# A change to a kernel

A Trainium2 kernel in Tile. Each change is traced through the code before it is run; then its result is given, and at the end why.

## The reference

~~~python
import math
import jax, jax.numpy as jnp
from jax import lax
import numpy as np
D_MODEL = 1024
BATCH = 1
SEQ = 2048
DEPTH = 2
N_MEM = 256
BLOCK_Q = 128
MIX_WIDTH = D_MODEL
MEM_WIDTH = D_MODEL // 4
MAIN_WIDTH = MIX_WIDTH - MEM_WIDTH
MEM_HEADS = 4
MEM_DIM = MEM_WIDTH // MEM_HEADS
MLA_V = 64
MLA_HEADS = MAIN_WIDTH // MLA_V
MLA_NOPE = 64
MLA_ROPE = 32
MLA_QK = MLA_NOPE + MLA_ROPE
Q_LORA = 384
KV_LORA = 256
ROPE_THETA = 10000.0
MAX_POS_OFFSET = 4096
FOX_DIM = 64
FOX_HEADS = MAIN_WIDTH // FOX_DIM
EPS = 1e-6
N_A = (DEPTH + 1) // 2
N_B = DEPTH // 2
A_IN = Q_LORA + KV_LORA + MLA_ROPE + MEM_WIDTH + MIX_WIDTH
B_IN = 3 * MAIN_WIDTH + FOX_HEADS + MEM_WIDTH + MIX_WIDTH
kernel_name = "hybrid_mla_fox_memory_trunk"
def rms_norm(x, g):
    xf = x.astype(jnp.float32)
    y = xf * lax.rsqrt(jnp.mean(xf * xf, axis=-1, keepdims=True) + EPS)
    return (y * g.astype(jnp.float32)).astype(x.dtype)
def split_cols(a, sizes):
    idx = np.cumsum(sizes)[:-1].tolist()
    return jnp.split(a, idx, axis=-1)
def rope(x, pos):
    half = x.shape[-1] // 2
    inv = ROPE_THETA ** (-jnp.arange(half, dtype=jnp.float32) / half)
    ang = pos.astype(jnp.float32)[..., None] * inv
    if x.ndim == 4:
        ang = ang[:, :, None, :]
    cos, sin = jnp.cos(ang), jnp.sin(ang)
    x1 = x[..., :half].astype(jnp.float32)
    x2 = x[..., half:].astype(jnp.float32)
    return jnp.concatenate([x1 * cos - x2 * sin, x2 * cos + x1 * sin], axis=-1).astype(x.dtype)
def causal_block_attention(q, k, v, scale, log_f_cum=None):
    B, S, H, Dk = q.shape
    nb = S // BLOCK_Q
    qb = q.reshape(B, nb, BLOCK_Q, H, Dk).swapaxes(0, 1)
    blk = jnp.arange(nb)
    key_pos = jnp.arange(S)
    if log_f_cum is not None:
        f_t = log_f_cum.transpose(0, 2, 1)
        fb = jnp.moveaxis(f_t.reshape(B, H, nb, BLOCK_Q), 2, 0)
        xs = (blk, qb, fb)
    else:
        xs = (blk, qb)
    def one_block(args):
        i, q_i = args[0], args[1]
        s = jnp.einsum('bqhd,bkhd->bhqk', q_i, k,
                       preferred_element_type=jnp.float32) * scale
        if log_f_cum is not None:
            s = s + (args[2][..., None].astype(jnp.float32) - f_t[:, :, None, :].astype(jnp.float32))
        q_pos = i * BLOCK_Q + jnp.arange(BLOCK_Q)
        mask = key_pos[None, :] <= q_pos[:, None]
        s = jnp.where(mask, s, -jnp.inf)
        p = jax.nn.softmax(s, axis=-1)
        return jnp.einsum('bhqk,bkhd->bqhd', p.astype(v.dtype), v)
    out = lax.map(one_block, xs)
    return out.swapaxes(0, 1).reshape(B, S, H, v.shape[-1])
def memory_attention(q, k, v):
    s = jnp.einsum('bshd,bmhd->bhsm', q, k,
                   preferred_element_type=jnp.float32) * (MEM_DIM ** -0.5)
    p = jax.nn.softmax(s, axis=-1)
    return jnp.einsum('bhsm,bmhd->bshd', p.astype(v.dtype), v)
def mla_mixer(c_q, c_kv, k_r, pos, q_norm, kv_norm, w_q_up, w_kv_up):
    B, S, _ = c_q.shape
    q = (rms_norm(c_q, q_norm) @ w_q_up).reshape(B, S, MLA_HEADS, MLA_QK)
    q_nope, q_rope = q[..., :MLA_NOPE], rope(q[..., MLA_NOPE:], pos)
    kv = (rms_norm(c_kv, kv_norm) @ w_kv_up).reshape(B, S, MLA_HEADS, MLA_NOPE + MLA_V)
    k_nope, v = kv[..., :MLA_NOPE], kv[..., MLA_NOPE:]
    k_rope = jnp.broadcast_to(rope(k_r, pos)[:, :, None, :], (B, S, MLA_HEADS, MLA_ROPE))
    qf = jnp.concatenate([q_nope, q_rope], axis=-1)
    kf = jnp.concatenate([k_nope, k_rope], axis=-1)
    out = causal_block_attention(qf, kf, v, MLA_QK ** -0.5)
    return out.reshape(B, S, MAIN_WIDTH)
def fox_mixer(q, k, v, f_logit, b_f):
    B, S, _ = q.shape
    log_f = jax.nn.log_sigmoid(f_logit.astype(jnp.float32) + b_f.astype(jnp.float32))
    log_f_cum = jnp.cumsum(log_f, axis=1)
    qh = q.reshape(B, S, FOX_HEADS, FOX_DIM)
    kh = k.reshape(B, S, FOX_HEADS, FOX_DIM)
    vh = v.reshape(B, S, FOX_HEADS, FOX_DIM)
    out = causal_block_attention(qh, kh, vh, FOX_DIM ** -0.5, log_f_cum)
    return out.reshape(B, S, MAIN_WIDTH)
def setup_inputs(seed: int = 0) -> dict:
    key = jax.random.key(seed)
    ks = jax.random.split(key, 16)
    f32 = jnp.float32
    def nrm(k, shape, fan_in):
        return jax.random.normal(k, shape, f32) * (fan_in ** -0.5)
    def gain(k, shape):
        return 1.0 + 0.01 * jax.random.normal(k, shape, f32)
    x = jax.random.normal(ks[0], (BATCH, SEQ, D_MODEL), f32)
    mem = jax.random.normal(ks[1], (BATCH, N_MEM, D_MODEL), f32)
    positions = (jax.random.randint(ks[2], (BATCH, 1), 0, MAX_POS_OFFSET, dtype=jnp.int32)
                 + jnp.arange(SEQ, dtype=jnp.int32)[None, :])
    return {
        "x": x,
        "mem": mem,
        "positions": positions,
        "norm_pre": gain(ks[3], (DEPTH, D_MODEL)),
        "norm_post": gain(ks[4], (DEPTH, D_MODEL)),
        "mem_norm": gain(ks[5], (D_MODEL,)),
        "w_mem_kv": nrm(ks[6], (DEPTH, D_MODEL, 2 * MEM_WIDTH), D_MODEL),
        "w_out": nrm(ks[7], (DEPTH, MIX_WIDTH, D_MODEL), MIX_WIDTH),
        "w_in_a": nrm(ks[8], (N_A, D_MODEL, A_IN), D_MODEL),
        "q_norm_a": gain(ks[9], (N_A, Q_LORA)),
        "kv_norm_a": gain(ks[10], (N_A, KV_LORA)),
        "w_q_up_a": nrm(ks[11], (N_A, Q_LORA, MLA_HEADS * MLA_QK), Q_LORA),
        "w_kv_up_a": nrm(ks[12], (N_A, KV_LORA, MLA_HEADS * (MLA_NOPE + MLA_V)), KV_LORA),
        "w_in_b": nrm(ks[13], (N_B, D_MODEL, B_IN), D_MODEL),
        "b_f": jax.random.uniform(ks[14], (N_B, FOX_HEADS), f32, 1.0, 4.0),
    }
def reference(x, mem, positions, norm_pre, norm_post, mem_norm, w_mem_kv, w_out,
              w_in_a, q_norm_a, kv_norm_a, w_q_up_a, w_kv_up_a, w_in_b, b_f):
    B, S, _ = x.shape
    M = mem.shape[1]
    mem_n = rms_norm(mem, mem_norm)
    h = x
    for i in range(DEPTH):
        j = i // 2
        hn = rms_norm(h, norm_pre[i])
        mkv = (mem_n @ w_mem_kv[i]).reshape(M, 2, MEM_HEADS, MEM_DIM) if False else \
            (mem_n @ w_mem_kv[i]).reshape(B, M, 2, MEM_HEADS, MEM_DIM)
        k_m, v_m = mkv[:, :, 0], mkv[:, :, 1]
        if i % 2 == 0:
            proj = hn @ w_in_a[j]
            c_q, c_kv, k_r, q_m, gate = split_cols(
                proj, [Q_LORA, KV_LORA, MLA_ROPE, MEM_WIDTH, MIX_WIDTH])
            main = mla_mixer(c_q, c_kv, k_r, positions, q_norm_a[j], kv_norm_a[j],
                             w_q_up_a[j], w_kv_up_a[j])
        else:
            proj = hn @ w_in_b[j]
            q, k, v, f_logit, q_m, gate = split_cols(
                proj, [MAIN_WIDTH, MAIN_WIDTH, MAIN_WIDTH, FOX_HEADS, MEM_WIDTH, MIX_WIDTH])
            main = fox_mixer(q, k, v, f_logit, b_f[j])
        mem_out = memory_attention(q_m.reshape(B, S, MEM_HEADS, MEM_DIM), k_m, v_m)
        y = jnp.concatenate([main, mem_out.reshape(B, S, MEM_WIDTH)], axis=-1) * jax.nn.silu(gate)
        h = h + rms_norm(y @ w_out[i], norm_post[i])
    return h
_drawn_inputs = setup_inputs
def setup_inputs(seed=0):
    import zlib
    import numpy as np
    out = dict(_drawn_inputs(seed))
    spreads = {}
    factors = {'norm_pre': 3.072,
     'norm_post': 5.169,
     'mem_norm': 6.571,
     'q_norm_a': 7.62,
     'kv_norm_a': 4.515}
    for name, (base, spread) in spreads.items():
        noise = np.random.default_rng([zlib.crc32(name.encode()), seed]).standard_normal(out[name].shape)
        drawn = base * np.exp(spread * noise) if base else spread * noise
        out[name] = __import__('jax').numpy.asarray(drawn.astype(out[name].dtype))
    for name, factor in factors.items():
        out[name] = (out[name] * factor).astype(out[name].dtype)
    return out
~~~

## The kernel

This version passes the check below. Parts that the changes do not touch are left out, as marked.

~~~python
import math
from contextlib import ExitStack
import numpy as np
import concourse.bass as bass
import concourse.tile as tile
from concourse import mybir
from concourse._compat import with_exitstack
F32 = mybir.dt.float32
F32R = mybir.dt.float32r
F16 = mybir.dt.float16
BF16 = mybir.dt.bfloat16
I32 = mybir.dt.int32
# ... lines 13 to 17 left out
P = 128
D = 1024
S = 2048
NT = S // P
KC = D // P
WC = 264
VW = 260
G = 512
NG = S // G
HEADS = 12
DH = 64
# ... lines 29 to 31 left out
QK = NOPE + ROPE
# ... lines 33 to 38 left out
NR = 4
FB = NR + 2 * NG
EPS = 1e-6
THETA = 10000.0
LEAD = {0: 5.0, 1: 5.0}
BATCH = 2
AHEAD = 5
# ... lines 46 to 53 stand in the diff
ROW_AFTER = 1024
NMS = AHEAD + 2
VALUES_AFTER = 3 * 1024
LOGP = 8.0 * math.log(2.0)
NEG = -1.0e30
SLOTS = {**{f"A{k}": 16384 for k in range(9)}, **{f"R{k}": 8448 for k in range(5)}, "S": 8192, "G": 3168, "Q": 4224}
A_CQ, A_CKV, A_KR, A_QM, A_GATE = 0, 384, 640, 672, 928
B_Q, B_K, B_V, B_F, B_QM, B_GATE = 0, 768, 1536, 2304, 2316, 2572
# ... lines 62 to 64 left out
def view(mem, at, shape, dtype, name):
    v = mem[0:shape[0], at:at + words(shape, dtype)]
    if dtype != mem.dtype:
# ... lines 68 to 72 left out
class Box:
# ... lines 74 to 76 left out
    def tile(self, shape, dtype, name=None, tag=None, bufs=None):
        tag = tag or name
        if tag not in self.tags:
            n = -(-words(shape, dtype) // 8) * 8
            at = []
            for _ in range(bufs or self.bufs):
                f = next((f for f in self.free if f[0].shape[1] - f[1] >= n), None)
                assert f is not None, (name, 4 * n, [4 * (f[0].shape[1] - f[1]) for f in self.free])
                at.append((f[0], f[1]))
                f[1] += n
            self.tags[tag] = [at, 0]
        t = self.tags[tag]
        t[1] += 1
        mem, at = t[0][(t[1] - 1) % len(t[0])]
        return view(mem, at, shape, dtype, name)
class Ring:
    def __init__(self, K, *slots):
        self.K, self.slots, self.w, self.k = K, slots[:-1], [], 0
        self.raw = K.box(slots[-1], bufs=2)
    def pair(self):
        k = self.k % 2
        self.k += 1
        if k == len(self.w):
            self.w.append(tuple(self.K.box(x, r=True).tile([P, KC, WC], F32R, name=n)
# ... lines 101 to 104 left out
        self.K, self.b = K, {}
    def tile(self, shape, dtype, name, tag=None, bufs=None):
        s = "S" if dtype == F32R else "G"
        if s not in self.b:
            self.b[s] = self.K.box(s, r=s == "S", bufs=2 if s == "S" else 3)
        return self.b[s].tile(shape, dtype, name="pst" if s == "S" else "gst")
class Turn:
    def __init__(self, *tiles):
        self.tiles, self.k = list(tiles), 0
    def next(self):
        self.k += 1
        return self.tiles[(self.k - 1) % len(self.tiles)]
    def keep(self, n):
        m = len(self.tiles)
        order = [(self.k + j) % m for j in range(m)]
        self.tiles = [self.tiles[j] for j in order if j < n]
        self.k = 0
class Later:
    def __init__(self, place):
        self.place, self.t = place, None
    def get(self):
        if self.t is None:
            self.t = self.place()
        return self.t
class Banks:
    def __init__(self, mem, *banks):
        self.mem, self.banks, self.k = mem, banks, 0
    def tile(self, shape, dtype, name=None, tag=None):
        self.k += 1
        return view(self.mem, self.banks[(self.k - 1) % len(self.banks)] * G, shape, dtype, name)
class BankRing:
    def __init__(self, mem, first, n):
        self.mem, self.first, self.n, self.at = mem, first, n, 0
    def tile(self, shape, dtype, name=None, tag=None):
        k = -(-words(shape, dtype) // G)
        if self.at + k > self.n:
            self.at = 0
        b = self.first + self.at
        self.at = (self.at + k) % self.n
        return view(self.mem, b * G, shape, dtype, name)
class Trunk:
# ... lines 146 to 200 left out
    def constants(self, ctx):
# ... lines 202 to 208 left out
        nc.gpsimd.affine_select(out=idf, in_=idf, compare_op=ALU.not_equal, fill=1.0, base=0,
                                pattern=[[-1, P]], channel_multiplier=1)
# ... lines 211 to 216 left out
        nc.gpsimd.affine_select(out=mkq, in_=mkq, compare_op=ALU.is_ge, fill=NEG, base=0,
                                pattern=[[1, P]], channel_multiplier=-1)
# ... lines 219 to 221 left out
        for base in (DH, QK):
            b = slice(base, base + 32)
            for sign in (1, -1):
                nc.gpsimd.affine_select(out=self.spread[b], in_=self.spread[b], compare_op=ALU.is_ge, fill=0.0, base=0,
                                        pattern=[[-sign, NR]], channel_multiplier=sign)
# ... lines 227 to 237 left out
        dp = ctx.enter_context(tc.tile_pool(name="scratch", bufs=1, space=DRAM))
# ... lines 239 to 243 left out
        self.qbs = [dp.tile([P, 2, S], F32, name=f"qbs{c}") for c in range(6)]
# ... lines 245 to 259 left out
    def box(self, *slots, r=False, bufs=1):
        return Box(self.pool, *slots, r=r, bufs=bufs)
# ... lines 262 to 264 left out
        return tuple(self.box(x, r=True).tile([P, KC, G], F32R, name="h" + n) for x, n in ((a, "h"), (b, "l")))
    def bcast_row(self, tile_, row_ap):
        self.nc.sync.dma_start(out=tile_, in_=row_ap.partition_broadcast(tile_.shape[0]))
    def norm_t(self, x, out, junk, sp, pp, gain, hi_out, lo_out, rb=None):
# ... lines 269 to 277 left out
        for half in range(2):
            hs = slice(half * 4, half * 4 + 4)
# ... lines 280 to 285 left out
    def prologue(self, pt, npt, src, gain, hn, g, HN, xs=None):
# ... lines 287 to 357 left out
    def rope_k(self, tp, pp, stp, g):
        nc = self.nc
        ts = slice(4 * g, 4 * g + 4)
# ... lines 361 to 382 left out
    def split_chunk(self, ring, raw, hi="pool", lo="dve"):
        n = raw[0].shape[-1]
        wh, wl = ring.pair()
        for half, w in enumerate(raw):
            hs = slice(half * KC // 2, (half + 1) * KC // 2)
# ... lines 388 to 399 left out
    def sink_split(self, stp, ps, m, dst, n=G, scale=1.0):
        st = stp.tile([P, 2, G], F32R, name="pst", tag="pst", bufs=2)
        sh, sl = st[0:m, 0, 0:n], st[0:m, 1, 0:n]
# ... lines 403 to 437 left out
    def chunks_in_turn(self, ring, jobs, split):
        raw = {}
        W = {}
# ... lines 441 to 448 left out
    def proj_a(self):
# ... lines 450 to 478 left out
        A, B = cols((0, 2 * P)), cols((2 * P, 3 * P), (A_QM, A_QM + P))
        am, bm = ((0, P, latent(0)), (P, P, latent(1))), ((0, P, latent(2)), (P, P, self.split(self.qms[0][0])))
        box = {}
# ... lines 482 to 495 left out
        def src(t):
            return i["x"][0, t * P:(t + 1) * P, :]
        gain = []
        def pgain():
            if not gain:
                gain.append(pt.tile([P, D], F32, name="pgain", bufs=1))
                self.bcast_row(gain[0], i["norm_pre"][0])
            return gain[0]
        first = self.box("A4")
# ... lines 505 to 526 left out
        for k, (_, run) in enumerate(jobs[:-2]):
            prep(k + 1)
            if k == 1:
                kt = self.box("Q")
# ... lines 531 to 547 left out
    def mem_norm(self, npt):
        nc, i = self.nc, self.i
        mp, xp, gp = self.box("A8", r=True), self.box("Q"), self.box("G")
        mh = mp.tile([P, KC, NMEM], F32R, name="mh")
        ml = mp.tile([P, KC, NMEM], F32R, name="ml")
        for t in range(NMEM // P):
# ... lines 554 to 559 left out
            gain = [lambda n=n: part(n) for n in range(0, D, G)]
# ... lines 561 to 563 left out
    def mem_k(self, env, l, wt, mem):
        stp, pp, _ = env
# ... lines 566 to 569 left out
    def mem_v(self, env, l, wt, mem, npt):
        stp, pp, _ = env
# ... lines 572 to 578 left out
    def up_start(self, pp):
        nc, i = self.nc, self.i
        B = {}
        def box(name, r=False):
            if name not in B:
                B[name] = self.box(name, r=r)
            return B[name]
        def part(name, c):
            n = 384 if name == "qr" else 768
            slot = dict(kn="A1", kv="A2", qn=("A3", "A3", "A4"), qr=("A3", "A5", "A7"))[name]
            b = box(slot if isinstance(slot, str) else slot[c], True)
            return tuple(b.tile([P, n], F32R, name=f"w{name}{x}{c}") for x in "hl")
        W = dict(kn=[], kv=[], qn=[], qr=[])
# ... lines 592 to 601 left out
        def tables(g, pp):
            ts = slice(4 * g, 4 * g + 4)
            rq = self.rtok[:, 0, ts][:, :, None, None].to_broadcast([P, 4, 8, HR])
            out = []
            for nm, j in (("rk", 1), ("rq", 0), ("c", None), ("s", None)):
                if j is None:
                    t = box("A0").tile([P, 4, 8, HR], F32, name="ux")
# ... lines 609 to 611 left out
                for k in range(4):
                    src = t[:, k].rearrange("p a b -> p (a b)") if j is None else \
# ... lines 614 to 631 left out
                w = box("A0").tile([P, HEADS * (NOPE + DH)], F32, name="uw", bufs=2).rearrange("p (h d) -> p h d", h=HEADS)
# ... lines 633 to 639 left out
            w = box("A0").tile([P, HEADS * (NOPE + DH)], F32, name="uw")[:, 0:HEADS * QK].rearrange("p (h d) -> p h d", h=HEADS)
# ... lines 641 to 651 left out
    def up_a(self):
        nc, i = self.nc, self.i
        W, cur, ahead, box = (self.up[k] for k in ("W", "cur", "ahead", "box"))
        stp, s2p, vp = self.box("A6", bufs=3), box("A7", True), self.box("S", bufs=2)
        pp, pv = self.banks(2, 3, 4, 5, 6, 7), self.banks(0, 1)
        raw = [box("A0").tile([P, HEADS * (NOPE + DH)], F32, name="uw")[:, 0:2 * G] for _ in range(2)]
        own = [s2p.tile([P, 2, G], F32R, name=f"us{k}") for k in range(3)]
        s2s = Turn(*own, *(x.bitcast(F32R).rearrange("p (a n) -> p a n", a=2) for x in raw))
        for g in range(NG):
            sl = slice(g * G, (g + 1) * G)
# ... lines 662 to 734 left out
    def proj_b(self, hn0):
# ... lines 736 to 762 left out
        (A, am), (B, bm) = (self.two(w, B_K + 2 * c * P, self.kbs[2 * c:2 * c + 2]) for c in range(2))
# ... lines 764 to 767 left out
        last = [self.two(w, b + 4 * P, d[4:6]) for b, d in ((B_K, self.kbs), (B_Q, self.qbs))]
# ... lines 769 to 782 left out
        for k, (_, run) in enumerate(jobs[:-2]):
# ... lines 784 to 829 left out
    def forget(self, tp, tb, fpp, fl):
# ... lines 831 to 849 left out
        nc.gpsimd.affine_select(out=tri, in_=tri, compare_op=ALU.is_ge, fill=0.0, base=0,
                                pattern=[[1, P]], channel_multiplier=-1)
# ... lines 852 to 861 left out
        nc.vector.tensor_copy(one, self.ones[0:HEADS, 0:1].to_broadcast([HEADS, G]))
        for b in range(NG):
            sl = slice(b * G, (b + 1) * G)
            for r in range(NR):
                nc.gpsimd.dma_start(out=self.fr[:, r, sl], in_=one)
            for g in range(NG):
                d = tb.tile([HEADS, G], F32, name="fd", tag="fd")
                nc.vector.tensor_scalar(d, F[:, sl], F[:, g * G:g * G + 1], -math.sqrt(DH), op0=ALU.subtract, op1=ALU.mult)
# ... lines 870 to 873 left out
                nc.gpsimd.dma_start(out=self.fr[:, NR + 2 * g, sl], in_=dh)
                nc.gpsimd.dma_start(out=self.fr[:, NR + 1 + 2 * g, sl], in_=dl)
    def load_r(self, dst, src):
        self.nc.sync.dma_start(out=dst.bitcast(F32), in_=src)
    def att_start(self, l):
        nc, B = self.nc, self.box
        if l == 0:
            km, ph, pl, pa, pb, sp, qq = B("R1", r=True), B("R2"), B("R3"), B("R4"), B("A0"), B("Q"), B("A8", r=True)
            pfs, vmp, vrp, nrp, ymp, qqs = (pa, pb, pb), sp, pa, pa, pb, (qq,) * 4
        else:
            km, ph, pa, ymp, qq = B("A4", r=True), B("A5"), B("A7"), B("A1"), B("R4", r=True)
            pl, pfs, vmp, vrp, nrp, sp, qqs = ph, (pa,) * 3, ymp, ymp, pa, pa, (km, km, qq, qq)
# ... lines 886 to 888 left out
        ap["ph"] = Turn(*(ph.tile([P, 2 * G], F16, name=f"ph{k}") for k in range(4)))
        ap["pl"] = Turn(*(pl.tile([P, 2 * G], F16, name=f"pl{k}") for k in range(4)))
        ap["pf"] = Turn(*(b.tile([P, 2 * G], F32, name=f"pf{k}") for k, b in enumerate(pfs)))
        ap["qq"] = Turn(*(Later(lambda b=b, k=k: b.tile([P, 2, G], F32R, name=f"qq{k}")) for k, b in enumerate(qqs)))
        ap["ymp"], ap["sp"] = ymp, sp
        ap["ym"] = Turn(*(ymp.tile([P, 4, 2 * DH], F32, name=f"ym{k}") for k in range(4)))
        ap["vrm"] = Turn(vrp.tile([P, MEMH * NMEM // P, DH], F32, name="vrm"))
        ap["pm"], ap["ps"], ap["pv"] = self.banks(2, 3), self.banks(5, 6), self.banks(0)
        self.l, self.yt = l, {}
        self.k_ones("m")
        self.v_ones("m")
# ... lines 900 to 909 stand in the diff
        if row is not None:
            for b in range(0, row.shape[-1], G):
                at = DH if j == "m" else QK
                self.hi("pool", row[:, b:b + G], self.ones[at:at + NR, 0:1].to_broadcast([NR, G]))
    def v_ones(self, j):
        self.nc.gpsimd.memset(self.v_t[j][:, :, 2 * DH:VC + 1], 1.0)
    def kv_place(self, j, k, v):
        self.k_t[j] = k.tile([P, 2, S], F32R, name="k" + j)
        self.v_t[j] = v.tile([P, NT, VC + 1], F16, name="v" + j)
        self.k_ones(j)
        if self.l == 0:
            self.v_ones(j)
    def att_head(self):
        l, B = self.l, self.box
        self.v0 = B("A2" if l == 0 else "A8")
        self.kv_place("0", B("A1" if l == 0 else "A2", r=True), self.v0)
        if l == 0:
            self.ap["vr"] = Turn(self.v0.tile([P, NT, 2 * DH], F32, name="vraw"))
# ... lines 928 to 947 stand in the diff
        if l:
            fewer = (10, 0.6, lambda: [ap[x].keep(5) for x in ("ph", "pl")])
# ... lines 950 to 971 stand in the diff
        boxes = {}
        def later(slot, shape, k):
            def place():
                if slot not in boxes:
                    boxes[slot] = B(slot, r=True)
                return boxes[slot].tile(shape, F32R, name=f"q{slot}{k}")
# ... lines 978 to 981 left out
            early, mid = few + [later("A7", q2, k) for k in range(4)], few
            late = few + [later("R1", q2, k) for k in range(2)]
        else:
            early, mid = few + [later(x, q2, k) for x in ("R2", "R3") for k in range(2)], ap["qa"].tiles
            late = mid + [later("A4", q1, k) for k in range(4)]
        free = max([k for k, u in enumerate(units) if u.kind == "mem"], default=0) + AHEAD + 2
# ... lines 988 to 994 stand in the diff
        wb = {}
        def tiles(c):
            if slots[c] not in wb:
                wb[slots[c]] = B(slots[c], r=True)
            W[c] = tuple(wb[slots[c]].tile([P, D], F32R, name=f"ow{x}{c}") for x in "hl")
# ... lines 1000 to 1009 left out
        def w_load(c):
            tiles(c)
            for k in range(2):
                self.load_r(W[c][k], self.ws[c, k])
# ... lines 1014 to 1020 left out
        with self.tc.manual_schedule(engines=order):
            run_units(heads, units, extra, fewer)
    def out_proj(self, l, resid, dst):
        nc, i, W, B = self.nc, self.i, self.W, self.box
        if l == 0:
            hn0 = self.hn0 = self.hn_tiles("A3", "A0")
# ... lines 1027 to 1038 stand in the diff
            nc.sync.dma_start(out=gt, in_=self.gs[l][t * P:(t + 1) * P, :])
            nc.sync.dma_start(out=yt, in_=self.ys[l][t * P:(t + 1) * P, :])
# ... lines 1041 to 1047 stand in the diff
                    nc.tensor.transpose(pt[:, j, :], gt[:, c * P:(c + 1) * P], self.idf)
                zh = zb.tile([P, 4, P], F32R, name="ozh", bufs=4)
                zl = zb.tile([P, 4, P], F32R, name="ozl", bufs=4)
                self.hi("act", zh, pt)
                self.lo("dve", zl, pt, zh)
# ... lines 1053 to 1058 stand in the diff
                nxt = z_prep(t + 1)
            ps = po.tile([P, D], F32, name="ops", tag="ops")
            last = l == 1 and t == NT - 1
            halves = (slice(0, G), slice(G, D))
            h = xp.tile([P, D], F32, name="oh")
            nc.sync.dma_start(out=h, in_=resid(t))
            o = xp.tile([P, D], F32, name="oo", bufs=2)
            ssq = sp.tile([P, 2], F32, name="ossq", bufs=3)
            for cols in ([[x] for x in halves] if last else [halves]):
                for c in range(KC):
                    zh, zl = (x[:, c % 4, :] for x in zs[c // 4])
                    wh, wl = W[c]
                    for j, (a, b) in enumerate(((zh, wh), (zh, wl), (zl, wh))):
# ... lines 1072 to 1074 left out
                if last:
                    ns = cols[0]
                    n = ns.start // G
                    o2 = xp.tile([P, D], F32, name="oo", bufs=2) if n == 0 else o2
                    nc.scalar.activation(o[:, ns], ps[:, ns], AF.Square, accum_out=ssq[:, n:n + 1])
                    nc.vector.tensor_tensor(out=o2[:, ns], in0=ps[:, ns], in1=gain[:, ns], op=ALU.mult)
            if last:
# ... lines 1082 to 1084 left out
            r = self.rstd(sp, ssq[:, 0:1], D, 1, bufs=3)
            if last:
                for eng, ns in zip((nc.scalar, nc.sync), halves):
                    nc.vector.scalar_tensor_tensor(out=o2[:, ns], in0=o2[:, ns], scalar=r, in1=h[:, ns], op0=ALU.mult, op1=ALU.add)
                    eng.dma_start(out=dst(t)[:, ns], in_=o2[:, ns])
                continue
            nc.vector.scalar_tensor_tensor(out=o, in0=ps, scalar=r, in1=gain, op0=ALU.mult, op1=ALU.mult)
            nc.vector.tensor_tensor(out=o, in0=o, in1=h, op=ALU.add)
            nc.scalar.dma_start(out=dst(t), in_=o)
            if l == 0 and t < 4:
                xn = self.xbox.tile([P, D], F32, name="nx", bufs=3)
                ts = slice(t * P, (t + 1) * P)
# ... lines 1097 to 1103 stand in the diff
    pend = []
    def rows(u):
        for f, _ in u.max_closures():
            f()
        u.nm_row()
    def ends(m):
        while len(pend) > m:
            o, s, box, _ = pend.pop(0)
# ... lines 1112 to 1126 stand in the diff
        ends(1)
    ends(0)
def run_units(heads, objs, extra=(), fewer=None):
    K = heads[0].K
# ... lines 1131 to 1136 stand in the diff
            cols += c
            if late and cols >= ROW_AFTER:
                maxq.append(late.pop())
        maxq.append((u, o.nm, 0))
# ... lines 1141 to 1146 stand in the diff
    width = [0] * n
    for u, s, w in steps:
        width[u] += w
    rate = sum(need) / sum(width)
    span, t, acc, lead = {}, 0.0, 0.0, 0.0
    for u, o in enumerate(objs):
# ... lines 1153 to 1156 left out
        span[o.hd.idx] = (span.get(o.hd.idx, (t0, 0))[0], t)
    lead += ROW_AFTER + 3 * 2 * G
    aux = []
    for hd in heads[1:]:
        a, b = span[hd.idx - 1]
        for fr, f, first in hd.prep():
            aux.append((a + fr * (b - a), hd.idx if first else 97, f))
    for h, fr, f in extra:
        a, b = span[h + 1]
        aux.append((a + fr * (b - a), 99, f))
    if fewer:
        h, fr, f = fewer
        aux.append((span[h + 1][0] + fr * (span[h + 1][1] - span[h + 1][0]), 98, f))
    aux.sort(key=lambda x: (x[0], x[1]))
    st = dict(k=0, done=0, dma=0)
    def run_aux(t, head=-1):
        rest = []
        for x in aux:
            if x[0] <= t or x[1] <= head:
                x[2]()
            else:
                rest.append(x)
        aux[:] = rest
    def fits(u, main):
        return u < n and all(objs[v].q is not objs[u].q for v in range(main, u))
    def q_ahead(upto, main):
        while st["dma"] <= upto and fits(st["dma"], main):
            objs[st["dma"]].q_dma()
            st["dma"] += 1
    def advance(main, target):
# ... lines 1187 to 1193 stand in the diff
                break
            run_aux(-10.0, objs[u].hd.idx)
            todo.append(f)
            st["done"] += c
            st["k"] += 1
        return todo
# ... lines 1200 to 1203 left out
    def values(i, done=False):
        while pend:
            o = pend[0][1]
            own = [x for x in pend if x[1] is o][:BATCH]
            ready = len(own) == BATCH or own[-1][4]
            later = sum(steps[j][2] for j in range(own[-1][0] + 1, i + 1))
            if not ready or not (done or later >= VALUES_AFTER or i + 1 - own[0][0] >= len(K.ap["ph"].tiles)):
# ... lines 1211 to 1213 left out
            if own[-1][4]:
                ends.append(o)
            del pend[:len(own)]
    t = 0
    box = None
    q_ahead(1, 0)
    run_aux(-1.0)
# ... lines 1221 to 1226 stand in the diff
            todo.pop(0)()
        m = len(todo) // 2
        for f in todo[:m]:
# ... lines 1230 to 1239 stand in the diff
        box = (o, box)
        values(i)
        t += w
    box[0].flow_lo(box[1])
    values(len(steps) - 1, True)
    close()
class Head:
    def __init__(self, K, l, kind, h):
        self.K, self.l, self.kind, self.h = K, l, kind, h
        self.idx = 0 if kind == "mem" else h + 1
        self.vsc = K.vscale[l + 2 * (kind == "mem")]
    def prep(self):
        K, nc, l, h, ap = self.K, self.K.nc, self.l, self.h, self.K.ap
        kind = self.kind
        r = slice((h % 2) * DH, (h % 2) * DH + DH)
        n = NT if kind != "mem" else MEMH * NMEM // P
        w = n * P
        sl = "m" if kind == "mem" else str(h % 2)
        kt, vt = K.k_t[sl], K.v_t[sl]
        s = self
        def k_dma(c):
            if kind == "mla":
                K.load_r(kt[0:NOPE, :, c], K.ks[h // 2][r, :, c])
                if h < 2:
                    K.load_r(kt[NOPE:QK, :, c], K.krs[:, :, c])
                return
            src = K.kbs[h // 2][r] if kind == "fox" else K.kms[l].rearrange("p a m n -> p a (m n)")
            K.load_r(kt[0:DH, :, c], src[:, 0:1, c].to_broadcast([DH, 2, c.stop - c.start]))
            K.load_r(kt[DH:P, 0, c], src[:, 1, c])
        def v_dma(a, b):
            if kind == "mem":
# ... lines 1271 to 1278 left out
        def k_const():
            if kind == "fox":
                K.load_r(kt[DH:DH + FB, 1], K.fr[h].bitcast(F32))
        def v_load(a, b):
            nc.sync.dma_start(out=vt[:, a:b], in_=K.vsp[h, :, a:b])
        def v_raw(a, b):
            return s.v[:, a:b] if kind == "mem" else K.v_pair[:, a:b, (h % 2) * DH:(h % 2 + 1) * DH]
# ... lines 1286 to 1289 left out
        self.kt, self.vt = (kt[:, 0], kt[:, 1]), vt
        if kind == "mem":
            return [(0, f, False) for f in (lambda: v_dma(0, n), lambda: k_dma(slice(0, w)), lambda: v_hi(0, n), lambda: v_lo(0, n))]
        out = [(0.04, k_const, True)]
        for k in range(NG):
            t = n // NG
            ab = (k * t, k * t + t)
            if kind == "fox":
                out.append((k if h < 1 else 0.3 + 0.1 * k, lambda ab=ab: v_load(*ab), False))
            else:
                for at, f in ((0.18 + 0.03 * k, v_dma), (0.4 + 0.08 * k, v_hi), (0.46 + 0.08 * k, v_lo)):
                    out.append((k if h < 1 else at, lambda f=f, ab=ab: f(*ab), False))
            out.append((k if h < 1 else 0.05 + 0.1 * k, lambda k=k: k_dma(slice(k * G, k * G + G)), True))
        out.sort(key=lambda x: x[0])
        return out
class Unit:
    def __init__(self, K, l, hd, h, g):
        self.K, self.l, self.hd, self.h, self.g = K, l, hd, h, g
        self.kind = hd.kind
# ... lines 1309 to 1332 stand in the diff
        if self.kind == "mla":
            K.load_r(qq[0:NOPE], K.qs[h // 2][r, :, sl])
            K.load_r(qq[NOPE:QK], K.qrs[h, :, :, :, sl])
            self.nmrow, self.at = qh[QK:QK + NR], QK
            self.passes = [((ka, QK + NR), (qh, QK + NR)), ((kb, QK), (qh, QK)), ((ka, QK), (ql, QK))]
            self.mx_ops = ((qh, QK), (ka, QK))
        else:
            src = K.qms[l][h // 2][r, :, sl]
            K.load_r(qq[0:DH], src)
            K.load_r(qh[DH:P], src[:, 0])
            self.nmrow, self.at = ql[DH:DH + NR], DH
            self.passes = [((ka, P), (qh, P)), ((kb, DH + NR), (ql, DH + NR))]
            self.mx_ops = ((qh, DH), (kb, DH))
    def max_closures(self):
        K, nc, g = self.K, self.K.nc, self.g
        ap = K.ap
        out = []
        def start():
            self.nms = 4 * (K.nmk % NMS)
            K.nmk += 1
            self.nmv = K.nmw[:, P + self.nms:P + self.nms + 4]
        def reduce(to, ps, negate):
            nc.vector.tensor_reduce(out=to, in_=ps, axis=AX.X, op=ALU.max, negate=negate)
        if not self.causal:
            w = self.nk * P
            for t in range(0, 4, G // w):
                def f(t=t):
                    (q, qr), (k, kr) = self.mx_ops
                    if t == 0:
                        start()
                    ps = ap["pm"].tile([P, G // w, w], F32, name="pm", tag="pm")
                    for j in range(G // w):
                        nc.tensor.matmul(ps[:, j], lhsT=q[0:qr, (t + j) * P:(t + j + 1) * P], rhs=k[0:kr, self.k0 * P:self.k0 * P + w],
                                         start=True, stop=True)
                    reduce(self.nmv[:, t:t + G // w], ps, True)
                out.append((f, G))
            return out
        self.nchunk = g + 1
        for t in range(4):
            nk = (4 * g + t + 1) * P
            for c in range(self.nchunk):
                def f(t=t, nk=nk, c=c):
                    (q, qr), (k, kr) = self.mx_ops
                    if t == 0 and c == 0:
                        start()
                        self.mx = K.sm.tile([P, 4, NG], F32, name="mx", tag="mx", bufs=AHEAD + 2)
                    x = c * G
                    w = min(G, nk - x)
                    ps = ap["pm"].tile([P, w], F32, name="pm", tag="pm")
                    nc.tensor.matmul(ps, lhsT=q[0:qr, t * P:(t + 1) * P], rhs=k[0:kr, x:x + w], start=True, stop=True)
                    to = self.mx[:, t, c:c + 1]
                    if x + w == nk:
                        nc.vector.tensor_tensor_reduce(out=ap["mj"].next()[:, 0:w], in0=ps, in1=K.mqk[:, G - w:G], scale=1.0,
                                                       scalar=-3.0e38, op0=ALU.add, op1=ALU.max, accum_out=to)
                    else:
                        reduce(to, ps, False)
                out.append((f, min(G, nk - c * G)))
        return out
    def nm(self):
        if not self.causal:
            return
        self.K.nc.vector.tensor_reduce(out=self.nmv, in_=self.mx[:, :, 0:self.nchunk], axis=AX.X, op=ALU.max, negate=True)
    def nm_row(self):
        K, nc = self.K, self.K.nc
        at, end = self.at, self.at + NR
        ps = K.ap["pm"].tile([end, P], F32, name="pn", tag="pm")
        a = P - at + self.nms
        nc.tensor.matmul(ps, lhsT=K.nmw[:, a:a + end], rhs=K.idr, start=True, stop=True)
        nc.vector.tensor_tensor(out=self.nmrow.rearrange("r (t q) -> r t q", t=NR),
                                in0=ps[at:end, None, :].to_broadcast([NR, NR, P]), in1=K.spread[at:end, :, None].to_broadcast([NR, NR, P]), op=ALU.mult)
        self.has_row = True
    def steps(self):
        g = self.g
        steps = []
        if self.causal:
            for j in range(0, 4 * g, 2):
                steps.append([(j, 0, 0, G, False), (j + 1, G, 0, G, False)])
            d = 4 * g
            steps.append([(d, 0, 0, G, True), (d + 1, G, P, G - P, True), (d + 3, 2 * G - P, 3 * P, P, True)])
            steps.append([(d + 2, 0, 2 * P, 2 * P, True)])
        else:
            steps.append([(0, 0, 0, G, False), (1, G, 0, G, False)])
        self.pv = None
        self.first = True
        return steps
    def main_closures(self):
        out = []
        steps = self.steps()
        for j, s in enumerate(steps):
# ... lines 1422 to 1424 left out
                if any(b[4] for b in s):
                    for half in range(0, w, G):
                        self.s_bank(s, half, box)
            def f(pend, s=s, w=w, box=box, last=j == len(steps) - 1):
                for half in range(0, w, G):
                    self.s_half(s, half, box)
# ... lines 1431 to 1437 stand in the diff
        pf, ph, pl = (ap[x].next() for x in ("pf", "ph", "pl"))
        box.update(pf=pf, ph=ph, pl=pl)
        for half in range(0, w, G):
            self.s_bank(blocks, half, box, ps[:, half:half + G])
# ... lines 1442 to 1452 stand in the diff
        if half in box:
            return box[half]
        if ps is None:
            ps = K.ap["ps"].tile([P, G], F32, name="ps", tag="ps")
        box[half] = ps
        o = [b[1] - half for b in blocks if b[4] and half <= b[1] < half + G]
        if len(o) == 1:
            nc.tensor.matmul(ps[:, o[0]:o[0] + P], lhsT=K.idb, rhs=K.mkq, start=True, stop=False, skip_group_check=True)
        elif o:
            n = (o[1] - o[0]) // P
            out = ps[:, o[0]:o[1] + P].rearrange("p (b c) -> p b c", c=P)[:, 0:n + 1:n]
            nc.tensor.matmul(out, lhsT=K.idb, rhs=K.mkq[:, None, :].to_broadcast([P, 2, P]), start=True, stop=False,
                             skip_group_check=True)
        return ps
    def s_half(self, blocks, half, box):
        K, nc = self.K, self.K.nc
# ... lines 1469 to 1474 left out
        w = max(b[1] + b[3] for b in blocks)
        ps = self.s_bank(blocks, half, box)
        self.s_logits(blocks, half, ps)
# ... lines 1478 to 1486 left out
    def s_logits(self, blocks, half, ps):
        nc = self.K.nc
        masked = any(b[4] for b in blocks)
        for kt, off, q0, bw, diag in blocks:
            if not half <= off < half + G:
                continue
            o = off - half
            n = len(self.passes)
            for i, ((k, kr), (q, qr)) in enumerate(self.passes):
                nc.tensor.matmul(ps[:, o:o + bw], lhsT=k[0:kr, (self.k0 + kt) * P:(self.k0 + kt + 1) * P],
                                 rhs=q[0:qr, q0:q0 + bw], start=i == 0 and not masked, stop=i == n - 1, skip_group_check=masked)
    def pv_steps(self, steps):
        K, nc = self.K, self.K.nc
# ... lines 1500 to 1502 left out
        todo = [(b, box["pl"], ((DH, DH + 1),)) for s, box in steps[::-1] for b in s]
        todo += [(b, box["ph"], ((DH, DH + 1), (0, DH))) for s, box in steps for b in s]
        for (kt, off, q0, w, diag), p, parts in todo:
# ... lines 1506 to 1513 left out
        K, nc, g, h = self.K, self.K.nc, self.g, self.h
# ... lines 1515 to 1528 left out
    K = Trunk(tc, ins, out)
# ... lines 1530 to 1551 left out
    for _ in gen:
# ... lines 1553 to 1569 left out
~~~

## The check

Each version is built for the chip and then run in the instruction-level simulator with its race detector on. The run must end, and the outputs must be finite and agree with the reference within bounds. A version can fail by a data race, a semaphore race, a deadlock, NaN or inf, wrong values, a read of memory that it has not written, or a refusal by the build. The simulator fills memory that was never written with NaN and refuses most reads of bytes that still belong to an earlier tile. Tile gives a tile its slot at its first write; tiles of one tag take their slots in the order in which the code first writes them, while other ready work may be reordered; a deadlock over slots is found when the kernel is built. The race detector takes semaphore waits and drains, with what follows from them, as order. Queue order serves between TensorE's matmuls and transposes, except in the row-tile case below; on another engine it does not order a compute instruction's write after an earlier compute instruction's read, whatever the distance. It also counts as data races, when nothing orders them, two engines on one PSUM bank and 32-partition quadrant, reads included; two matmuls from different row tiles of one tiling mode into one bank and quadrant; and two Pool instructions in which different Q7 cores both read or both write the same 16 partitions, the cores being counted from each operand's start partition. A wait on an engine's compute instruction covers its earlier compute instructions. Most reads of SBUF or PSUM bytes last written under another tensor's name are refused, padding included.

## Change 1, to the kernel above

~~~diff
--- before.py
+++ after.py
@@ -46,8 +46,10 @@
 MORE_Q = 6
 PV_AHEAD = 120
 EARLY_AHEAD = 1500
+ROWS_AHEAD = 600
 MEM_EARLY = {0: 6, 1: 8}
-MEM_FIRST = {0: 4, 1: 4}
+MEM_READY = {0: 2, 1: 2}
+MEM_FIRST = {0: 4, 1: 2}
 MEM_AFTER = {0: (2, 3), 1: (1, 3)}
 POOL_SHARE = {"mla": 0.45, "fox": 0.75, "mem": 0.5}
 RUNUP = 1.7
@@ -900,10 +902,11 @@
         mem = self.mem_head = Head(self, l, "mem", 0)
         self.mem_units = [Unit(self, l, mem, h, g) for h in range(MEMH) for g in range(NG)]
         first = [self.mem_units.pop(0) for _ in range(MEM_EARLY[l])]
-        for u in first:
+        ready = self.mem_units[:MEM_READY[l]]
+        for u in first + ready:
             u.q = ap["qq"].next()
         with self.tc.high_priority(offset=EARLY_AHEAD):
-            run_early(mem, first)
+            run_early(mem, first, ready)
     def k_ones(self, j):
         k = self.k_t[j]
         row = k[DH:DH + NR, 1] if j == "m" else k[QK:QK + NR, 0] if self.l == 0 else None
@@ -928,20 +931,46 @@
         self.head0 = Head(self, l, "mla" if l == 0 else "fox", 0)
         for _, f, _ in self.head0.prep():
             f()
+        self.ready = {}
+        if l == 0:
+            return
+        self.max_mask(self.ap["sp"], self.ap["sp"])
+        self.qb_t = {}
+        self.qb_place("A6", 0)
+        with self.tc.high_priority(offset=ROWS_AHEAD):
+            for g in range(NG):
+                u = self.ready[g] = Unit(self, l, self.head0, 0, g)
+                u.q_row()
+                for f, _ in u.max_closures():
+                    f()
+                u.nm()
+                u.nm_row()
+    def max_mask(self, mb, jb):
+        mqk = self.mqk = mb.tile([P, G], BF16, name="mqk")
+        self.ap["mj"] = Turn(jb.tile([P, G], BF16, name="mj"))
+        self.nc.gpsimd.memset(mqk, 0.0)
+        self.nc.gpsimd.affine_select(out=mqk[:, G - P:G], in_=mqk[:, G - P:G], compare_op=ALU.is_ge, fill=NEG, base=0,
+                                     pattern=[[-1, P]], channel_multiplier=1)
+    def qb_place(self, slot, odd):
+        nb = DH + FB
+        box = self.box(slot, r=True)
+        for g in range(NG):
+            t = self.qb_t[g + NG * odd] = box.tile([nb, 2, G], F32R, name=f"qb{g}")
+            ind = self.v0.tile([FB, G], F32, name="ind")
+            self.nc.gpsimd.memset(ind, 1.0)
+            for lo_b, hi_b in ((-(NR + 2 * g), 0), (0, NR + 1 + 2 * g)):
+                self.nc.gpsimd.affine_select(out=ind, in_=ind, compare_op=ALU.is_ge, fill=0.0, base=lo_b + hi_b,
+                                             pattern=[[0, G]], channel_multiplier=1 if lo_b else -1)
+            self.nc.vector.tensor_copy(t[DH:nb], ind[:, None, :].to_broadcast([nb - DH, 2, G]))
     def attention(self):
         nc, l, ap, B = self.nc, self.l, self.ap, self.box
-        nb = DH + FB
         v0, yb = self.v0, B("A6" if l == 0 else "R0")
         ap["y"] = Turn(*(yb.tile([P, 4, 2 * DH], F32, name=f"y{k}") for k in range(4)))
-        self.kv_place("1", B("A3" if l == 0 else "A6", r=True), yb if l == 0 else B("Q"))
+        self.kv_place("1", B("A3" if l == 0 else "A0", r=True), yb if l == 0 else B("Q"))
         ap["pm"], ap["ps"], ap["pv"] = self.banks(1, 2, 3), BankRing(self.psum, 4, 4), self.banks(0)
         gb, fewer = B("G"), None
-        mb, jb = (v0, yb) if l == 0 else (ap["sp"],) * 2
-        mqk = self.mqk = mb.tile([P, G], BF16, name="mqk")
-        ap["mj"] = Turn(jb.tile([P, G], BF16, name="mj"))
-        nc.gpsimd.memset(mqk, 0.0)
-        nc.gpsimd.affine_select(out=mqk[:, G - P:G], in_=mqk[:, G - P:G], compare_op=ALU.is_ge, fill=NEG, base=0,
-                                pattern=[[-1, P]], channel_multiplier=1)
+        if l == 0:
+            self.max_mask(v0, yb)
         more = (v0, yb, gb, ap["sp"]) if l == 0 else (ap["ymp"], gb, v0, v0)
         for k, b in enumerate(more):
             ap[("ph", "pl")[k % 2]].tiles.append(b.tile([P, 2 * G], F16, name=f"more{k}"))
@@ -950,22 +979,13 @@
         if l:
             qa = B("R1", r=True)
             ap["qa"] = Turn(*(Later(lambda k=k: qa.tile([P, G], F32R, name=f"qa{k}")) for k in range(4)))
-            qb = B("A3", r=True), B("A0", r=True)
-            self.qb_t = [qb[j // NG].tile([nb, 2, G], F32R, name=f"qb{j}") for j in range(2 * NG)]
-            for g in range(NG):
-                ind = v0.tile([FB, G], F32, name="ind")
-                nc.gpsimd.memset(ind, 1.0)
-                for lo_b, hi_b in ((-(NR + 2 * g), 0), (0, NR + 1 + 2 * g)):
-                    nc.gpsimd.affine_select(out=ind, in_=ind, compare_op=ALU.is_ge, fill=0.0, base=lo_b + hi_b,
-                                            pattern=[[0, G]], channel_multiplier=1 if lo_b else -1)
-                for j in (g, g + NG):
-                    nc.vector.tensor_copy(self.qb_t[j][DH:nb], ind[:, None, :].to_broadcast([nb - DH, 2, G]))
+            self.qb_place("A3", 1)
         heads = [self.head0] + [Head(self, l, "mla" if l == 0 else "fox", h) for h in range(1, HEADS)]
         mu = self.mem_units
         units = [mu.pop(0) for _ in range(min(MEM_FIRST[l], len(mu)))]
         for h, hd in enumerate(heads):
             for g in range(NG):
-                units.append(Unit(self, l, hd, hd.h, g))
+                units.append(self.ready[g] if h == 0 and self.ready else Unit(self, l, hd, hd.h, g))
                 if g in MEM_AFTER[l] and mu:
                     units.append(mu.pop(0))
         units += mu
@@ -988,7 +1008,7 @@
         used = {}
         for k, u in enumerate(units):
             ts = early if u.kind == "mem" or l == 0 and u.hd.idx < MORE_Q else late if k > free else mid
-            u.q = min(ts, key=lambda q: used.get(q, -1))
+            u.q = u.q or min(ts, key=lambda q: used.get(q, -1))
             used[u.q] = k
         W = self.W = {}
         slots = ("A4", "A4", "A5", "A5", "A7", "A7", "R0", "S") if l == 0 else ("R2", "R3", "R4", "S", "A2", "A2", "A8", "A8")
@@ -1027,12 +1047,6 @@
         zb, gb, xp = (B("A1", r=True), B("A2"), B("A8")) if l == 0 else (B("A1", r=True), B("A3"), B("A4"))
         sp = self.sm
         pt_, po, npt = self.banks(2, 3), self.banks(4, 6), self.banks(0, 1)
-        gain = xp.tile([P, D], F32, name="ogain")
-        self.bcast_row(gain, i["norm_post"][l])
-        if l == 0:
-            self.xbox = B("A6")
-            gpre = self.gpre = self.xbox.tile([P, D], F32, name="ogpre")
-            self.bcast_row(gpre, i["norm_pre"][1])
         def z_prep(t):
             gt = gb.tile([P, D], F32, name="ogt", bufs=2)
             yt = gb.tile([P, D], F32, name="oyt", bufs=2)
@@ -1041,7 +1055,7 @@
             zs = []
             for half in range(2):
                 hs = slice(half * 4 * P, half * 4 * P + 4 * P)
-                nc.gpsimd.tensor_tensor(out=gt[:, hs], in0=gt[:, hs], in1=yt[:, hs], op=ALU.mult)
+                (nc.vector if t < 2 else nc.gpsimd).tensor_tensor(out=gt[:, hs], in0=gt[:, hs], in1=yt[:, hs], op=ALU.mult)
                 pt = pt_.tile([P, 4, P], F32, name="opt", tag="opt")
                 for j in range(4):
                     c = half * 4 + j
@@ -1053,6 +1067,12 @@
                 zs.append((zh, zl))
             return zs
         nxt = z_prep(0)
+        gain = xp.tile([P, D], F32, name="ogain")
+        self.bcast_row(gain, i["norm_post"][l])
+        if l == 0:
+            self.xbox = B("A6")
+            gpre = self.gpre = self.xbox.tile([P, D], F32, name="ogpre")
+            self.bcast_row(gpre, i["norm_pre"][1])
         for t in range(NT):
             zs = nxt
             if t + 1 < NT:
@@ -1097,7 +1117,7 @@
                 self.norm_t(o, xn, xn, sp, npt, gpre, hn0[0][:, :, ts], hn0[1][:, :, ts], rb=3)
             if t == NT - 4:
                 yield
-def run_early(mem, objs):
+def run_early(mem, objs, ready):
     K = mem.K
     for _, f, _ in mem.prep():
         f()
@@ -1112,15 +1132,16 @@
             with K.tc.high_priority(offset=PV_AHEAD):
                 o.pv_steps([(s, box)])
             o.finish()
-    for u in objs[:3]:
+    both = objs + ready
+    for u in both[:3]:
         u.q_dma()
-    for u in objs[:2]:
+    for u in both[:2]:
         rows(u)
     for k, u in enumerate(objs):
-        if k + 3 < len(objs):
-            objs[k + 3].q_dma()
-        if k + 2 < len(objs):
-            rows(objs[k + 2])
+        if k + 3 < len(both):
+            both[k + 3].q_dma()
+        if k + 2 < len(both):
+            rows(both[k + 2])
         for pre, f, _ in u.main_closures():
             pre()
             f(pend)
@@ -1131,6 +1152,8 @@
     n = len(objs)
     maxq, late = [], []
     for u, o in enumerate(objs):
+        if o.has_row:
+            continue
         cols = 0
         for f, c in o.max_closures():
             maxq.append((u, f, c))
@@ -1141,6 +1164,9 @@
         late.append((u, o.nm_row, 0))
     maxq.append(late.pop())
     steps = [(u, s, max(b[1] + b[3] for b in s)) for u, o in enumerate(objs) for s in o.steps()]
+    cur = [1] * n
+    for u, o in enumerate(objs):
+        cur[u] = o.hd.idx or cur[max(u, 1) - 1]
     need = [0] * n
     for u, f, c in maxq:
         need[u] += c
@@ -1187,7 +1213,7 @@
         todo = []
         while st["k"] < len(maxq):
             u, f, c = maxq[st["k"]]
-            if u > main and not (st["done"] + c <= target and u <= main + AHEAD):
+            if objs[u].hd.idx > cur[main] + 1 or u > main and not (st["done"] + c <= target and u <= main + AHEAD):
                 break
             q_ahead(u + 2, main)
             if st["dma"] <= u:
@@ -1221,6 +1247,7 @@
     for i, (u, s, w) in enumerate(steps):
         o = objs[u]
         run_aux(t)
+        q_ahead(u + 2, u)
         close()
         todo = advance(u, min(t * rate + lead, RUNUP * (t + 4 * G) + need[0]))
         while todo and not o.has_row:
@@ -1230,10 +1257,13 @@
             f()
         assert o.has_row
         before, box = box, {}
-        o.flow(s, box)
+        o.flow(s, box, st["k"] == len(maxq) and not todo)
         if before:
             before[0].flow_lo(before[1])
         before = None
+        if st["k"] == len(maxq) and not todo:
+            o.flow_lo(box)
+            box["dve"] = False
         for f in todo[m:]:
             f()
         pend.append((i, o, s, box, i + 1 == len(steps) or steps[i + 1][0] != u))
@@ -1309,24 +1339,31 @@
         self.causal = self.kind != "mem"
         self.nk = 4 * (g + 1) if self.causal else NMEM // P
         self.k0 = 0 if self.causal else h * (NMEM // P)
-        self.q, self.has_row = None, False
+        self.q, self.has_row, self.loaded, self.mx_ops = None, False, False, None
         self.scale = QK ** -0.5 if self.kind == "mla" else DH ** -0.5
+    def q_row(self):
+        K, h, g = self.K, self.h, self.g
+        if self.mx_ops:
+            return
+        kb, nb = self.hd.kt[1], DH + FB
+        qb = self.qb = K.qb_t[g + NG * (h % 2)]
+        K.load_r(qb[0:DH], K.qbs[h // 2][(h % 2) * DH:(h % 2) * DH + DH, :, g * G:(g + 1) * G])
+        self.mx_ops = ((qb[:, 0], nb), (kb, nb))
+        self.nmrow, self.at = qb[DH:DH + NR, 1], DH
     def q_dma(self):
         K, l, h, g = self.K, self.l, self.h, self.g
         ap = K.ap
         sl = slice(g * G, (g + 1) * G)
         r = slice((h % 2) * DH, (h % 2) * DH + DH)
         ka, kb = self.hd.kt
+        if self.loaded:
+            return
+        self.loaded = True
         if self.kind == "fox":
-            src = K.qbs[h // 2][r, :, sl]
+            self.q_row()
             qa = self.q.get()
-            qb = K.qb_t[g + NG * (h % 2)]
-            nb = DH + FB
-            K.load_r(qb[0:DH], src)
-            K.load_r(qa, src[:, 0].unsqueeze(0).to_broadcast([2, DH, G]))
-            self.mx_ops = ((qb[:, 0], nb), (kb, nb))
-            self.nmrow, self.at = qb[DH:DH + NR, 1], DH
-            self.passes = [((ka, P), (qa, P)), ((kb, nb), (qb[:, 1], nb))]
+            K.load_r(qa, K.qbs[h // 2][r, 0, sl].unsqueeze(0).to_broadcast([2, DH, G]))
+            self.passes = [((ka, P), (qa, P)), ((kb, DH + FB), (self.qb[:, 1], DH + FB))]
             return
         qq = self.q.get()
         qh, ql = qq[:, 0], qq[:, 1]
@@ -1431,7 +1468,7 @@
                 pend.append((self, s, box, last))
             out.append((pre, f, w))
         return out
-    def flow(self, blocks, box):
+    def flow(self, blocks, box, last):
         K, nc, ap = self.K, self.K.nc, self.K.ap
         w = box["w"] = max(b[1] + b[3] for b in blocks)
         ps = ap["ps"].tile([P, 2 * G], F32, name="ps", tag="ps")
@@ -1442,11 +1479,12 @@
             self.s_logits(blocks, half, box[half])
         nc.scalar.activation(pf[:, 0:w], ps[:, 0:w], AF.Exp, scale=self.scale, bias=LOGP)
         K.hi("act", ph[:, 0:w], pf[:, 0:w])
-        if w > G:
+        box["dve"] = w <= G or last
+        if not box["dve"]:
             K.lo("pool", pl[:, 0:w], pf[:, 0:w], ph[:, 0:w])
     def flow_lo(self, box):
         w = box["w"]
-        if w <= G:
+        if box["dve"]:
             self.K.lo("dve", box["pl"][:, 0:w], box["pf"][:, 0:w], box["ph"][:, 0:w])
     def s_bank(self, blocks, half, box, ps=None):
         K, nc = self.K, self.K.nc
~~~

### Trace

1. The diff, in order:
- Constants: `ROWS_AHEAD`, `MEM_READY` = 2 per layer, `MEM_FIRST[1]` 4→2.
- `att_start`: the next two memory units also get `qq` tiles and go to `run_early` as `ready`.
- `att_head`, layer 1: `mqk`/`mj` from `ap["sp"]`, even `qb` set in A6, and the four units of fox head 0 get maxima and rows (pm banks 2, 3).
- `attention`: k1 moves A6→A0, odd `qb` goes to A3, ready units are reused, `u.q` is kept.
- `out_proj`: `gain`, `gpre` and box A6 come after `z_prep(0)`; the product runs on DVE for t<2.
- `run_early`, `run_units`: ready units, `cur`, a new break, a `q_ahead` per step.
- `flow`: the tail computes its low part on DVE. `Unit`: `q_row`, `loaded`.

2. Early memory units. Layer 0: 6 objs + 2 ready = 8. `both[:3]` load, `both[:2]` get rows; k=0 loads 3 and rows 2; k=4 loads 7; k=5 rows 7. Layer 1: 8+2=10; k=6 loads 9, k=7 rows 9. Every ready unit is loaded and has a row. With four tiles, `both[k+3]` takes the tile of unit k-1, whose step is already written. Closed.

3. Are the ready tiles overwritten before their main step? `ready` is a slice, so those units stay in `mem_units` and are popped first: `MEM_FIRST` 4 and 2 both include them. `u.q = u.q or min(...)` keeps the object; `Later` defines no `__len__`, so it is truthy. `used[u.q] = k` records it, and `fits` refuses a load while a unit from main on holds the same object. Whether `few` is `ap["qq"].tiles` is in lines left out; no printed layer-0 candidate names A8, and A8 is next taken in `out_proj`.

4. Space for `qb`. NG=4, FB=4+8=12, nb=76. A tile [76, 2, 512] fp32 is 4096 bytes, four make 16384, exactly A6 or A3. k1 is [128, 2, 2048] fp32 = 16384 in A0. `ind` has one tag in the `v0` box, so the second `qb_place` reuses the same 2048 bytes. A8 total is unchanged. Names `qb0..3` recur in different boxes.

5. Who writes the bytes that ready fox units read? `qb_place` copies `ind` to rows 64..75 of both planes; `q_row` loads rows 0..63 of both; `nm_row` writes rows 64..67 of plane 1. The maximum reads plane 0 rows 0..75 against `kb` rows 0..75: `k_dma` fills 0..63 and `k_const` fills 64..75, both run by the `head0.prep()` loop just above. `mqk` is memset and selected before the closures. The main pass reads `self.qb[:, 1]` after the row write. Complete.

6. Could A6 or `qbs[0]` be unready at `att_head`? A6 held `xbox` with `gpre` and three `nx`: 16384 bytes. Layer 1's `att_start` takes A4, A5, A7, A1 and `att_head` A8, A2; A3 and A0 hold `hn0`. That leaves A6 as the remaining A slot, consistent with its choice. `last` names chunks 4:6 of K and Q, suggesting `qbs[0]` comes earlier. The call site and `proj_b`'s use of A6 are left out, so this is unproved; no printed line contradicts it.

7. PSUM in `att_head`: `ap["pm"]` is banks 2 and 3 of the shared `psum` memory, as in `att_start`. Each tile is one matmul and one DVE read before its bank comes round. The Trainium skill wants two engines kept apart by bank and quadrant; accesses of two engines to one tensor's bank are serialised by the generated waits, priority offsets included.

8. Queue of maxima, layer 1. Units: 0,1 mem ready; 2,3 fox g0,g1; 4 mem; 5,6 fox; 7 mem; 8 on is head 1. `maxq` starts at unit 4. Its row sits after 1024 columns of unit 7, and 7 <= 4+5. At main 4, t = 2048+1280+3328 = 6656, so the bound with `need[0]`=0 is 1.7*8704 = 14796 against 2048 needed. Unit 7's row follows 1280 columns of unit 8, whose idx 2 is not above `cur`+1 = 2. Closed.

9. Layer 0, where `need[0]` also falls to 0. Unit 2: t=2048, 1.7*4096=6963 against 2048. Unit 3: 8704 against 3328. Head 0 g1 (unit 5): t=5376, 12620 against about 7700. g2: t=8704, 18278 against about 13100. The other bound has `lead` with 4096 added over its hidden maximum; a row waits for at most about 1500 following columns. `assert o.has_row` should hold.

10. `q_ahead(u + 2, u)`: ready fox units have no `maxq` entries, so this call makes sure that their `qa` is loaded. `fits(u, u)` has an empty range, so unit u always loads. `q_dma` finds `mx_ops` set, skips reloading `qb`, and keeps the row. `hd.kt` for later heads is set when the `aux` list calls `prep()`. Reach is main+7, while heads h and h+2 are at least 8 units apart, so a live `qb` tile is not overwritten.

11. Late tiles in A4 replace `km`. `free` is last mem + 7, so the first late unit is last mem + 8 and loads with main past the last mem unit. Layer 1's last mem is now unit 19, in head 2. The W loads into R2 to R4 are timed in lines left out; one before unit 19 would meet live tiles. This remains unproved.

12. `flow` tail: the condition is evaluated twice with `st["k"]` and `todo` unchanged in between. When true, `dve` is set, the Pool call is skipped, `flow_lo` writes `pl` once, then `dve` is False so the later call does nothing. When false, the old path runs. `pl` is written before the `values` call that reads it in both cases.

13. `out_proj`: `ogain` is used only after `z_prep(0)`; `xp` needs 4096+4096+8192 = 16384 bytes, unchanged. DVE takes two fp32 SBUF inputs starting at partition 0: legal. Gb in A3 follows odd `qb`, whose readers are all earlier code.

14. Weighing: no certain fault appears. The riskiest new access is the early load and row write of head 0's `qb` in A6 with its read of `qbs[0]`; `if self.mx_ops: return` and the prior `head0.prep()` close the values, while A6's timing and the W loads rest on unseen lines. The forecast is a pass.

Verdict before the run: it passes the check (chance of passing: 77 in 100).

### Result

The version passed the check.

## Why change 1 passed

A near version produced NaN or inf:

~~~text
NonfiniteError: dt.float32@banks_64_set+2048:[[4096, 128], [1, 1024]]_acted has 4056 nonfinite elements, 3.094482421875%
~~~

From that version to this one:

~~~diff
--- before.py
+++ after.py
@@ -1165,4 +1165,7 @@
     maxq.append(late.pop())
     steps = [(u, s, max(b[1] + b[3] for b in s)) for u, o in enumerate(objs) for s in o.steps()]
+    cur = [1] * n
+    for u, o in enumerate(objs):
+        cur[u] = o.hd.idx or cur[max(u, 1) - 1]
     need = [0] * n
     for u, f, c in maxq:
@@ -1211,5 +1214,5 @@
         while st["k"] < len(maxq):
             u, f, c = maxq[st["k"]]
-            if u > main and not (st["done"] + c <= target and u <= main + AHEAD):
+            if objs[u].hd.idx > cur[main] + 1 or u > main and not (st["done"] + c <= target and u <= main + AHEAD):
                 break
             q_ahead(u + 2, main)
~~~

The easiest place to break is the live K tile. Heads h and h+2 share one, by `sl = "m" if kind == "mem" else str(h % 2)`. Once the memory units have run out, layer 1's head 3 ends at unit 23 and head 5 starts at unit 28. That is exactly `main + AHEAD`, so `u <= main + AHEAD` lets head 5's maxima be taken up while unit 23 is main. `run_aux(-10.0, objs[u].hd.idx)` then runs head 5's `k_const` and all four `k_dma` entries. They overwrite the keys before unit 23's `s_logits` reads them. Generated waits keep this written order, so no race is reported.

`objs[u].hd.idx > cur[main] + 1` stops it: with main in head 3 (idx 4), only idx up to 5 (head 4) is admitted, and that uses the other tile. `cur` gives a memory unit the preceding head's idx.

The near version differs only by `cur` and this test, and it went nonfinite. Likely course: foreign keys against a row maximum taken with the right keys, so the `Exp` overflows. The message names a [128, 1024] activation access, not the pair or the head. The rule comes from the code. The passing kernel before the change had no such guard; pacing by `st["done"] + c <= target` likely held it back (part of `lead` is left out).

On a chip. No chip run of this version is shown, and a pass in the simulator leaves that open.

The trace in hindsight. The pass was forecast, but the real risk was not closed. Step 8 tested the new break only for a stall ("not above `cur`+1 = 2"), never for what it prevents. Step 10 came nearest: its "at least 8 units apart" is right for `qb`, but from head h's last unit head h+2 starts 5 units on, and the shared K tile was not tested. Step 14's choice of "riskiest new access" is false: the K reload guarded by `cur` is the one the near run shows breaking. Steps 3, 6 and 11 rested on left-out lines (`few`, A6's timing, the W loads). The pass settles these doubts for the simulator only.

To carry over. When a change alters how far work runs ahead in a software pipeline, check every buffer which that lookahead reloads, keys as well as queries, measuring from the last unit that still reads it rather than the first.
